# GLA constant loads moved to the GpSimd DMA queue, and the MLA query tile split into separate nope and rope tiles

A Trainium2 kernel in Tile, reviewed for correctness before it was run.

## The reference

~~~python
import jax, jax.numpy as jnp
from jax import lax
import numpy as np
D_MODEL = 2048
BATCH = 1
SEQ = 256
DEPTH = 1
GRID_W = 64
CTX_LEN = 256
EPS = 1e-6
MLA_HEADS = 8
MLA_Q_RANK = 512
MLA_KV_RANK = 512
MLA_NOPE = 128
MLA_ROPE = 64
MLA_V = 128
MLA_QK = MLA_NOPE + MLA_ROPE
MLA_SCALE = MLA_QK ** -0.5
ROPE_THETA = 10000.0
ATTN_BLOCK = 128
SGU_WIDTH = 512
SGU_GROUPS = 4
SGU_GROUP_DIM = SGU_WIDTH // SGU_GROUPS
SGU_CHUNK = 128
GLA_HEADS = 4
GLA_DK = 64
GLA_DV = 128
GLA_GATE_RANK = 16
GLA_GATE_NORM = 16.0
GLA_CHUNK = 64
MIX_WIDTH = MLA_HEADS * MLA_V + SGU_WIDTH + GLA_HEADS * GLA_DV
IN_SPLITS = (MLA_Q_RANK, MLA_KV_RANK, MLA_ROPE,
             SGU_WIDTH, SGU_WIDTH,
             GLA_HEADS * GLA_DK, GLA_HEADS * GLA_DK,
             GLA_HEADS * GLA_DV, GLA_HEADS * GLA_DV,
             GLA_GATE_RANK, GLA_GATE_RANK)
D_IN = sum(IN_SPLITS)
MOE_GROUPS = 4
MOE_PER_GROUP = 4
MOE_EXPERTS = MOE_GROUPS * MOE_PER_GROUP
MOE_TOPK = 2
D_EXPERT = 1024
kernel_name = 'hybrid_mla_sgu_gla_hmoe_dit'
def rmsnorm(x, gain):
    xf = x.astype(jnp.float32)
    y = xf * lax.rsqrt(jnp.mean(xf * xf, axis=-1, keepdims=True) + EPS)
    return (y * gain.astype(jnp.float32)).astype(x.dtype)
def modulate(h, shift, scale):
    return h * (1 + scale) + shift
def split_in(z):
    return jnp.split(z, np.cumsum(IN_SPLITS)[:-1].tolist(), axis=-1)
def axial_rope_tables(n_tokens):
    rows = n_tokens // GRID_W
    row = jnp.repeat(jnp.arange(rows, dtype=jnp.int32), GRID_W)
    col = jnp.tile(jnp.arange(GRID_W, dtype=jnp.int32), rows)
    n_freq = MLA_ROPE // 4
    inv_freq = ROPE_THETA ** (-jnp.arange(n_freq, dtype=jnp.float32) / n_freq)
    ang = jnp.concatenate([row[:, None].astype(jnp.float32) * inv_freq,
                           col[:, None].astype(jnp.float32) * inv_freq], axis=-1)
    return jnp.cos(ang), jnp.sin(ang)
def apply_axial_rope(t, cos, sin):
    n_freq = MLA_ROPE // 4
    def rot(u, c, s):
        u1, u2 = jnp.split(u, 2, axis=-1)
        return jnp.concatenate([u1 * c - u2 * s, u1 * s + u2 * c], axis=-1)
    t_row, t_col = jnp.split(t, 2, axis=-1)
    return jnp.concatenate([rot(t_row, cos[..., :n_freq], sin[..., :n_freq]),
                            rot(t_col, cos[..., n_freq:], sin[..., n_freq:])], axis=-1)
def mla_qkv(c_q, c_kv, k_pe_shared, q_norm, w_uq, kv_norm, w_ukv, q_gain, k_gain, rope):
    B, N, _ = c_q.shape
    q = (rmsnorm(c_q, q_norm) @ w_uq).reshape(B, N, MLA_HEADS, MLA_QK)
    kv = (rmsnorm(c_kv, kv_norm) @ w_ukv).reshape(B, N, MLA_HEADS, MLA_NOPE + MLA_V)
    k_nope, v = jnp.split(kv, [MLA_NOPE], axis=-1)
    k_pe = jnp.broadcast_to(k_pe_shared[:, :, None, :], (B, N, MLA_HEADS, MLA_ROPE))
    k = jnp.concatenate([k_nope, k_pe], axis=-1)
    q = rmsnorm(q, q_gain)
    k = rmsnorm(k, k_gain)
    if rope is not None:
        cos, sin = rope
        q = jnp.concatenate([q[..., :MLA_NOPE], apply_axial_rope(q[..., MLA_NOPE:], cos, sin)], axis=-1)
        k = jnp.concatenate([k[..., :MLA_NOPE], apply_axial_rope(k[..., MLA_NOPE:], cos, sin)], axis=-1)
    return q, k, v
def latent_attention(q, k, v, k_ctx, v_ctx):
    B, S, H, _ = q.shape
    keys = jnp.concatenate([k_ctx, k], axis=1)
    vals = jnp.concatenate([v_ctx, v], axis=1)
    n_blk = S // ATTN_BLOCK
    q_blocks = q.reshape(B, n_blk, ATTN_BLOCK, H, MLA_QK).transpose(1, 0, 2, 3, 4)
    def one_block(qb):
        s = jnp.einsum('bqhd,bkhd->bhqk', qb, keys).astype(jnp.float32) * MLA_SCALE
        p = jax.nn.softmax(s, axis=-1).astype(vals.dtype)
        return jnp.einsum('bhqk,bkhd->bqhd', p, vals)
    o = lax.map(one_block, q_blocks)
    return o.transpose(1, 0, 2, 3, 4).reshape(B, S, H * MLA_V)
def context_attention(q, k, v):
    B, L, H, _ = q.shape
    s = jnp.einsum('bqhd,bkhd->bhqk', q, k).astype(jnp.float32) * MLA_SCALE
    p = jax.nn.softmax(s, axis=-1).astype(v.dtype)
    return jnp.einsum('bhqk,bkhd->bqhd', p, v).reshape(B, L, H * MLA_V)
def spatial_gating(zu, zv, v_gain, w_s, b_s):
    B, N, _ = zu.shape
    shape = (B, N // SGU_CHUNK, SGU_CHUNK, SGU_GROUPS, SGU_GROUP_DIM)
    u = jax.nn.gelu(zu).reshape(shape)
    v = rmsnorm(jax.nn.gelu(zv).reshape(shape), v_gain)
    v = jnp.einsum('gts,bcsgd->bctgd', w_s, v) + b_s.T[:, :, None]
    return (u * v).reshape(B, N, SGU_WIDTH)
def gla_inputs(zq, zk, zv, zg_f, zg_b, wg_f, bg_f, wg_b, bg_b):
    B, N, _ = zq.shape
    q = zq.reshape(B, N, GLA_HEADS, GLA_DK) * GLA_DK ** -0.5
    k = zk.reshape(B, N, GLA_HEADS, GLA_DK)
    v = zv.reshape(B, N, GLA_HEADS, GLA_DV)
    g_f = (jax.nn.log_sigmoid((zg_f @ wg_f + bg_f).astype(jnp.float32)) / GLA_GATE_NORM).reshape(B, N, GLA_HEADS, GLA_DK)
    g_b = (jax.nn.log_sigmoid((zg_b @ wg_b + bg_b).astype(jnp.float32)) / GLA_GATE_NORM).reshape(B, N, GLA_HEADS, GLA_DK)
    return q, k, v, g_f, g_b
def gla_scan(q, k, v, g, s0):
    B, N, H, _ = q.shape
    n_chunk = N // GLA_CHUNK
    def to_chunks(t):
        return t.reshape(B, n_chunk, GLA_CHUNK, H, t.shape[-1]).transpose(1, 0, 3, 2, 4)
    incl = jnp.tril(jnp.ones((GLA_CHUNK, GLA_CHUNK), dtype=bool))[:, :, None]
    def step(S, inp):
        qi, ki, vi, gi = inp
        qf, kf, vf = qi.astype(jnp.float32), ki.astype(jnp.float32), vi.astype(jnp.float32)
        b = jnp.cumsum(gi, axis=2)
        o_inter = jnp.einsum('bhtd,bhde->bhte', qf * jnp.exp(b), S)
        diff = b[:, :, :, None, :] - b[:, :, None, :, :]
        decay = jnp.exp(jnp.where(incl, diff, -jnp.inf))
        a = jnp.einsum('bhtd,bhsd,bhtsd->bhts', qf, kf, decay)
        o = o_inter + jnp.einsum('bhts,bhse->bhte', a, vf)
        b_last = b[:, :, -1:, :]
        S = jnp.exp(b_last[:, :, 0, :])[..., None] * S + jnp.einsum('bhsd,bhse->bhde', kf * jnp.exp(b_last - b), vf)
        return S, o
    S, o = lax.scan(step, s0, (to_chunks(q), to_chunks(k), to_chunks(v), to_chunks(g)))
    o = o.transpose(1, 0, 3, 2, 4).reshape(B, N, H, GLA_DV).astype(v.dtype)
    return o, S
def gla_bidirectional(q, k, v, g_f, g_b, s0_f, s0_b):
    flip = lambda t: jnp.flip(t, axis=1)
    o_f, s_f = gla_scan(q, k, v, g_f, s0_f)
    o_b, s_b = gla_scan(flip(q), flip(k), flip(v), flip(g_b), s0_b)
    return o_f + flip(o_b), s_f, s_b
def gla_final_state(k, v, g):
    G = jnp.cumsum(g, axis=1)
    w = jnp.exp(G[:, -1:] - G)
    return jnp.einsum('bnhd,bnhe->bhde', k.astype(jnp.float32) * w, v.astype(jnp.float32))
def gla_output(o, r, gain):
    B, N = o.shape[:2]
    return rmsnorm(o, gain).reshape(B, N, GLA_HEADS * GLA_DV) * jax.nn.silu(r)
def hier_moe(h, w_group, b_group, w_expert, b_expert, w1, w3, w2):
    g_prob = jax.nn.softmax((h @ w_group + b_group).astype(jnp.float32), axis=-1)
    g_w, g_sel = lax.top_k(g_prob, 1)
    e_logits = (h @ w_expert + b_expert).astype(jnp.float32)
    e_logits = e_logits.reshape(e_logits.shape[:-1] + (MOE_GROUPS, MOE_PER_GROUP))
    e_in = jnp.take_along_axis(e_logits, g_sel[..., None], axis=-2)[..., 0, :]
    e_w, e_sel = lax.top_k(jax.nn.softmax(e_in, axis=-1), MOE_TOPK)
    e_w = e_w / jnp.sum(e_w, axis=-1, keepdims=True)
    expert_id = g_sel * MOE_PER_GROUP + e_sel
    combine = jnp.sum(jax.nn.one_hot(expert_id, MOE_EXPERTS, dtype=jnp.float32)
                      * (g_w * e_w)[..., None], axis=-2).astype(h.dtype)
    out = jnp.zeros_like(h)
    for e in range(MOE_EXPERTS):
        act = jax.nn.silu(h @ w1[e]) * (h @ w3[e])
        out = out + combine[..., e:e + 1] * (act @ w2[e])
    return out
def setup_inputs(seed: int = 0) -> dict:
    key = jax.random.key(seed)
    keys = jax.random.split(key, 40)
    counter = [0]
    def nrm(shape, scale=1.0):
        k = keys[counter[0]]
        counter[0] += 1
        return jax.random.normal(k, shape, jnp.float32) * scale
    def gain(shape):
        return 1.0 + nrm(shape, 0.02)
    D = D_MODEL
    return {
        'x': nrm((BATCH, SEQ, D)),
        'c': nrm((BATCH, D)),
        'ctx': nrm((BATCH, CTX_LEN, D)),
        'c_ctx': nrm((D,)),
        'norm1_g': gain((DEPTH, D)),
        'norm2_g': gain((DEPTH, D)),
        'ada_w': nrm((DEPTH, D, 6 * D), 0.5 * D ** -0.5),
        'ada_b': nrm((DEPTH, 6 * D), 0.02),
        'w_in': nrm((DEPTH, D, D_IN), D ** -0.5),
        'mla_q_norm': gain((DEPTH, MLA_Q_RANK)),
        'mla_w_uq': nrm((DEPTH, MLA_Q_RANK, MLA_HEADS * MLA_QK), MLA_Q_RANK ** -0.5),
        'mla_kv_norm': gain((DEPTH, MLA_KV_RANK)),
        'mla_w_ukv': nrm((DEPTH, MLA_KV_RANK, MLA_HEADS * (MLA_NOPE + MLA_V)), MLA_KV_RANK ** -0.5),
        'mla_q_gain': gain((DEPTH, MLA_QK)),
        'mla_k_gain': gain((DEPTH, MLA_QK)),
        'sgu_norm': gain((DEPTH, SGU_GROUPS, SGU_GROUP_DIM)),
        'sgu_w': nrm((DEPTH, SGU_GROUPS, SGU_CHUNK, SGU_CHUNK), SGU_CHUNK ** -0.5),
        'sgu_b': gain((DEPTH, SGU_GROUPS, SGU_CHUNK)),
        'gla_wg_f': nrm((DEPTH, GLA_GATE_RANK, GLA_HEADS * GLA_DK), GLA_GATE_RANK ** -0.5),
        'gla_bg_f': nrm((DEPTH, GLA_HEADS * GLA_DK), 0.1),
        'gla_wg_b': nrm((DEPTH, GLA_GATE_RANK, GLA_HEADS * GLA_DK), GLA_GATE_RANK ** -0.5),
        'gla_bg_b': nrm((DEPTH, GLA_HEADS * GLA_DK), 0.1),
        'gla_out_norm': gain((DEPTH, GLA_DV)),
        'w_out': nrm((DEPTH, MIX_WIDTH, D), MIX_WIDTH ** -0.5),
        'moe_w_group': nrm((DEPTH, D, MOE_GROUPS), D ** -0.5),
        'moe_b_group': nrm((DEPTH, MOE_GROUPS), 0.01),
        'moe_w_expert': nrm((DEPTH, D, MOE_EXPERTS), D ** -0.5),
        'moe_b_expert': nrm((DEPTH, MOE_EXPERTS), 0.01),
        'moe_w1': nrm((DEPTH, MOE_EXPERTS, D, D_EXPERT), D ** -0.5),
        'moe_w3': nrm((DEPTH, MOE_EXPERTS, D, D_EXPERT), D ** -0.5),
        'moe_w2': nrm((DEPTH, MOE_EXPERTS, D_EXPERT, D), D_EXPERT ** -0.5),
    }
def reference(x, c, ctx, c_ctx, norm1_g, norm2_g, ada_w, ada_b, w_in,
              mla_q_norm, mla_w_uq, mla_kv_norm, mla_w_ukv, mla_q_gain, mla_k_gain,
              sgu_norm, sgu_w, sgu_b,
              gla_wg_f, gla_bg_f, gla_wg_b, gla_bg_b, gla_out_norm,
              w_out, moe_w_group, moe_b_group, moe_w_expert, moe_b_expert, moe_w1, moe_w3, moe_w2):
    B, S, _ = x.shape
    cos, sin = axial_rope_tables(S)
    rope = (cos[:, None, :].astype(x.dtype), sin[:, None, :].astype(x.dtype))
    zero_state = jnp.zeros((B, GLA_HEADS, GLA_DK, GLA_DV), jnp.float32)
    for l in range(DEPTH):
        ctx_out = l < DEPTH - 1
        mod_x = jnp.split((jax.nn.silu(c) @ ada_w[l] + ada_b[l])[:, None, :], 6, axis=-1)
        mod_c = jnp.split((jax.nn.silu(c_ctx) @ ada_w[l] + ada_b[l])[None, None, :], 6, axis=-1)
        h = modulate(rmsnorm(x, norm1_g[l]), mod_x[0], mod_x[1])
        hc = modulate(rmsnorm(ctx, norm1_g[l]), mod_c[0], mod_c[1])
        (cq_x, ckv_x, kpe_x, zu_x, zv_x, gq_x, gk_x, gv_x, gr_x, ggf_x, ggb_x) = split_in(h @ w_in[l])
        (cq_c, ckv_c, kpe_c, zu_c, zv_c, gq_c, gk_c, gv_c, gr_c, ggf_c, ggb_c) = split_in(hc @ w_in[l])
        q_x, k_x, v_x = mla_qkv(cq_x, ckv_x, kpe_x, mla_q_norm[l], mla_w_uq[l], mla_kv_norm[l],
                                mla_w_ukv[l], mla_q_gain[l], mla_k_gain[l], rope)
        q_c, k_c, v_c = mla_qkv(cq_c, ckv_c, kpe_c, mla_q_norm[l], mla_w_uq[l], mla_kv_norm[l],
                                mla_w_ukv[l], mla_q_gain[l], mla_k_gain[l], None)
        a_x = latent_attention(q_x, k_x, v_x, k_c, v_c)
        b_x = spatial_gating(zu_x, zv_x, sgu_norm[l], sgu_w[l], sgu_b[l])
        q_gc, k_gc, v_gc, gf_c, gb_c = gla_inputs(gq_c, gk_c, gv_c, ggf_c, ggb_c,
                                                  gla_wg_f[l], gla_bg_f[l], gla_wg_b[l], gla_bg_b[l])
        if ctx_out:
            o_gc, s_f, s_b = gla_bidirectional(q_gc, k_gc, v_gc, gf_c, gb_c, zero_state, zero_state)
        else:
            s_f = gla_final_state(k_gc, v_gc, gf_c)
            s_b = gla_final_state(jnp.flip(k_gc, axis=1), jnp.flip(v_gc, axis=1), jnp.flip(gb_c, axis=1))
        q_gx, k_gx, v_gx, gf_x, gb_x = gla_inputs(gq_x, gk_x, gv_x, ggf_x, ggb_x,
                                                  gla_wg_f[l], gla_bg_f[l], gla_wg_b[l], gla_bg_b[l])
        o_gx, _, _ = gla_bidirectional(q_gx, k_gx, v_gx, gf_x, gb_x, s_f, s_b)
        c_x = gla_output(o_gx, gr_x, gla_out_norm[l])
        mix_x = jnp.concatenate([a_x, b_x, c_x], axis=-1)
        x = x + mod_x[2] * (mix_x @ w_out[l])
        h2 = modulate(rmsnorm(x, norm2_g[l]), mod_x[3], mod_x[4])
        x = x + mod_x[5] * hier_moe(h2, moe_w_group[l], moe_b_group[l], moe_w_expert[l], moe_b_expert[l],
                                    moe_w1[l], moe_w3[l], moe_w2[l])
        if ctx_out:
            a_c = context_attention(q_c, k_c, v_c)
            b_c = spatial_gating(zu_c, zv_c, sgu_norm[l], sgu_w[l], sgu_b[l])
            c_c = gla_output(o_gc, gr_c, gla_out_norm[l])
            mix_c = jnp.concatenate([a_c, b_c, c_c], axis=-1)
            ctx = ctx + mod_c[2] * (mix_c @ w_out[l])
            h2c = modulate(rmsnorm(ctx, norm2_g[l]), mod_c[3], mod_c[4])
            ctx = ctx + mod_c[5] * hier_moe(h2c, moe_w_group[l], moe_b_group[l], moe_w_expert[l], moe_b_expert[l],
                                            moe_w1[l], moe_w3[l], moe_w2[l])
    return x
_drawn_inputs = setup_inputs
def setup_inputs(seed=0):
    import zlib
    import numpy as np
    out = dict(_drawn_inputs(seed))
    spreads = {}
    factors = {'norm1_g': 5.692,
     'norm2_g': 5.148,
     'ada_b': 2.668,
     'mla_q_norm': 8.0,
     'mla_w_uq': 3.148,
     'mla_kv_norm': 8.0,
     'mla_q_gain': 8.0,
     'mla_k_gain': 8.0,
     'sgu_norm': 8.0,
     'sgu_b': 8.0,
     'gla_wg_f': 3.682,
     'gla_bg_f': 8.0,
     'gla_wg_b': 4.176,
     'gla_bg_b': 8.0,
     'gla_out_norm': 8.0,
     'moe_b_group': 8.0,
     'moe_b_expert': 35.515}
    for name, (base, spread) in spreads.items():
        noise = np.random.default_rng([zlib.crc32(name.encode()), seed]).standard_normal(out[name].shape)
        drawn = base * np.exp(spread * noise) if base else spread * noise
        out[name] = __import__('jax').numpy.asarray(drawn.astype(out[name].dtype))
    for name, factor in factors.items():
        out[name] = (out[name] * factor).astype(out[name].dtype)
    return out
~~~

## The kernel before

This version passed the check below.

Parts that the change does not touch are left out, as marked.

~~~python
import math
from contextlib import ExitStack, nullcontext
import numpy as np
import concourse.bass as bass
import concourse.tile as tile
from concourse import mybir
from concourse.masks import make_identity
F32 = mybir.dt.float32
F32R = mybir.dt.float32r
I32 = mybir.dt.int32
U8 = mybir.dt.uint8
AF = mybir.ActivationFunctionType
OP = mybir.AluOpType
AX = mybir.AxisListType
PSUM = bass.MemoryType.PSUM
D = 2048
KT = 16
SEQ = 256
EPS = 1e-6
HEADS = 8
NQ = 4
KQ = KT // NQ
LV = 7
CAP = 64
GCAP = 128
MLA_SCALE = 192 ** -0.5
X_A = 1088
ZU, ZV, ZL, ZR, ZB = 0, 512, 1024, 1536, 2048
ZQ, ZK, ZG, ZO = 0, 256, 512, 544
CK, CG, CL, CB = 0, 256, 288, 800
LN_EXP_SET = "natural_log_exp_and_others"
# ... lines 32 to 79 left out
class Kern:
    NG = 9
    PLAN = (24, 30, 10, 2, 20, 30, 8)
# ... lines 83 to 88 left out
    def pool(self, **kw):
        if kw.get("space") is None:
            kw["reuse_waits"] = "tile"
        return self.tc.tile_pool(**kw)
    def bank(self, tag, bufs, parts=128, cols=512):
        t = self.ps.tile([128, 512], F32, name="ps" + tag, tag="ps" + tag, bufs=bufs)
# ... lines 95 to 111 left out
    def rstd(self, pool, ssq, n, w, name):
        nc = self.nc
        v = pool.tile([128, w], F32, name=name + "_v")
        y = pool.tile([128, w], F32, name=name + "_y")
        t = pool.tile([128, w], F32, name=name + "_t")
# ... lines 117 to 124 left out
    def place(self):
        pool = self.ring[-1 if self.chunks % 5 in (1, 3) else 0]
        self.chunks += 1
        return pool.tile([128, 1024], F32, name="raw", tag="raw")
    def part(self, src, cols, k0, nk, pools=None):
# ... lines 130 to 133 left out
        hi = hip.tile([128, 1024], F32R, name="hi", tag="hi")
        lo = lop.tile([128, 1024], F32R, name="lo", tag="lo")
# ... lines 136 to 152 left out
    def setup(self):
        nc, tc, T = self.nc, self.tc, self.T
        P = self.es.enter_context
        self.cp = P(self.pool(name="const", bufs=1))
        self.ps = P(self.pool(name="ps", bufs=1, space=PSUM))
        self.cw_dram = P(self.pool(name="dram", bufs=1, space=bass.MemoryType.DRAM)).tile([128, 2, 16], F32, name="cw_dram")
        cp = self.cp
        self.ident = cp.tile([128, 128], F32, name="ident")
        make_identity(nc, self.ident)
        self.ones = cp.tile([128, 128], F32, name="ones")
        nc.gpsimd.memset(self.ones, 1.0)
        self.sc = cp.tile([128, 32], F32, name="sc")
        self.cw = cp.tile([128, 2, 16], F32, name="cw")
        self.mod2 = cp.tile([128, 2, KT], F32, name="mod2")
        nc.scalar.preload_act_table_set(LN_EXP_SET)
    def front_pools(self, es):
        P = es.enter_context
# ... lines 170 to 175 left out
    def phase1(self):
        nc, tc, T = self.nc, self.tc, self.T
        zA = self.xz.tile([128, 2, D], F32, name="zA", tag="z").rearrange("p a c -> p (a c)")
# ... lines 179 to 181 left out
        self.zxB = self.zB.tile([128, 2, ZB], F32, name="zxB", tag="zb")
        self.zR_guard = self.pool(name="zR", bufs=1, side="right")
        self.zR = self.zR_guard.__enter__()
        self.zxR = self.zR.tile([128, 2, ZO], F32, name="zxR")
        with ExitStack() as ph, ExitStack() as p1:
            zC = ph.enter_context(self.pool(name="zC", bufs=1, side="right"))
            self.zcB = zC.tile([128, 2, CB], F32, name="zcB")
# ... lines 189 to 192 left out
            crow = ip.tile([32, 128], F32, name="crow")
            vrow = ip.tile([59, 128], F32, name="vrow")
# ... lines 195 to 199 left out
            self.xs = [self.hp.tile([128, 4, 1024], F32, name="xs0", tag="h3"), ip.tile([128, 4, 1024], F32, name="xs1")]
            self.h_new = lambda q: (ip if q == 0 else self.hp).tile([128, 2, KQ, 512], F32R, name=f"hT{q}", tag=f"h{q}")
# ... lines 202 to 210 left out
            col = self.col = self.cp.tile([128, 139], F32, name="col")
# ... lines 212 to 222 left out
            e = sp.tile([128, 32], F32, name="sil_e")
# ... lines 224 to 227 left out
            mt = self.maccp.tile([128, 1024], F32, name="macc", tag="macc")
# ... lines 229 to 232 left out
            ssq = sp.tile([128, 2, 4], F32, name="ssq")
# ... lines 234 to 278 left out
    def ada1(self, f0, nf):
        nc = self.nc
        T = self.T
# ... lines 282 to 301 left out
        def copies():
            nc.scalar.activation(self.s4, st["ps"], AF.Copy)
        def cols():
            cps = self.B()
            md = st["md"] = self.sp.tile([128, 2, 8, 2], F32, name="md", bufs=2)[:, :, :nf]
            for j in range(4):
                nc.tensor.transpose(cps[:, j * 128:(j + 1) * 128], self.s4[:, j * 128:(j + 1) * 128], self.ident)
            cv = cps.rearrange("p (j s i v) -> p s i j v", j=4, s=2, i=2)[:, :, :, :, 0:2]
            for sec in range(2):
# ... lines 311 to 318 left out
        def hcol(j):
            def f():
# ... lines 321 to 326 left out
                for i in range(4):
                    nc.tensor.transpose(tp[:, i * 128:(i + 1) * 128], self.xs[k // 8][:, i, k % 8 * 128:(k % 8 + 1) * 128], self.ident)
                full = self.sp.tile([128, 512], F32, name="hfull", bufs=2)
                md = st["md"]
# ... lines 331 to 337 left out
    CH = [[([(2368, 2624), (3648, 3680)], ("zxR", ZK), ("zcB", CK)), ([(2624, 3136)], ("zxB", ZL), ("zcB", CL)),
# ... lines 339 to 341 left out
    def w_in_steps(self, k0, k1, chunk):
# ... lines 343 to 348 left out
        def part(kk):
            def f():
# ... lines 351 to 354 left out
                for t in range(nt):
# ... lines 356 to 363 left out
                    if kk + n == k1:
                        name, c = xd if t < 2 else cd
                        dst = getattr(self, name)[:, t % 2, c:c + w]
                        if k0 == 0:
                            nc.scalar.activation(dst, acc[t][:, :w], AF.Copy)
                        else:
                            nc.vector.tensor_tensor(dst, acc[t][:, :w], dst, op=OP.add)
            return f
        return [part(kk) for kk in range(k0, k1, per)]
    def ada2_steps(self, sec, acc_fn, fin, bias):
        nc = self.nc
        T = self.T
# ... lines 376 to 392 left out
    def row_fin(self, acc, h, bank=None):
        nc = self.nc
        for j in range(2):
            a = (bank or self.A)()
            s = slice(j * 512, (j + 1) * 512)
            nc.tensor.matmul(a, self.ones, acc[:, s], start=True, stop=True)
            nc.scalar.activation(acc[:, s], a, AF.Copy)
    def col_fin(self, which):
        def f(acc, h):
# ... lines 402 to 413 left out
    def bias_row(self, pool, name, sec):
        r = pool.tile([128, D], F32, name=name)
        self.nc.gpsimd.memset(r, 0.0)
        self.nc.gpsimd.dma_start(r[0:1], self.T["ada_b"][0:1, sec * D:(sec + 1) * D])
        return r
    def make_fills(self):
        def row(name):
            return lambda h: getattr(self, name)[:, h * 1024:(h + 1) * 1024]
        acc = lambda h: self.maccp.tile([128, 1024], F32, name="macc", tag="macc")
# ... lines 423 to 426 left out
        steps = scale2 + gate2 + gate1 + shift2
        self.fill = [[steps.pop(0) for _ in range(n)] for n in self.PLAN] + [steps]
    def fills(self):
        return self.fill.pop(0)
    def bcast(self, ap, n):
        return bass.AP(tensor=ap.tensor, offset=ap.offset, ap=[[0, 128], [1, n]])
    def mixer_consts(self, wp):
        nc = self.nc
        T = self.T
        sw = wp.tile([128, LV, 128], F32, name="sgw", tag="W", bufs=2)[:, :4]
        nc.gpsimd.dma_start(sw, T["sgu_w"][0].rearrange("g t s -> t g s"))
        tab = wp.tile([128, LV, 128], F32, name="tab", tag="qw").rearrange("p a b -> p (a b)")
        rope, gq = tab[:, :256].rearrange("p (t a e) -> p t a e", t=2, a=2), tab[:, 256:320]
        nc.gpsimd.dma_start(rope, T["k_rope"].rearrange("(t p) a e -> p t a e", p=128))
        nc.gpsimd.dma_start(gq, self.bcast(T["mla_q_gain"][0, 128:192], 64))
        sb = tab[:4, 320:448]
        nc.gpsimd.dma_start(sb, T["sgu_b"][0])
        rq = self.rq = self.zR.tile([128, 2, 2, 64], F32, name="rq")
        self.sbT = self.zR.tile([128, 4], F32, name="sgbT")
        def turn():
            tp = self.B()
            for g in range(4):
                nc.tensor.transpose(tp[:, g * 128:(g + 1) * 128], sw[:, g], self.ident)
            nc.vector.tensor_copy(self.swT.rearrange("p a b -> p (a b)"), tp)
            bt = self.B()
            nc.tensor.transpose(bt[:, :4], sb, self.ident[:4, :4])
            nc.vector.tensor_copy(self.sbT, bt[:, :4])
            v = lambda a: a.rearrange("p (r u f) -> p r u f", r=2, u=2)
            for t in range(2):
                nc.vector.tensor_tensor(rq[:, t, 0], rope[:, t, 0], gq, op=OP.mult)
                for u in range(2):
                    nc.vector.tensor_tensor(v(rq[:, t, 1])[:, :, u], v(rope[:, t, 1])[:, :, u], v(gq)[:, :, 1 - u], op=OP.mult)
        return turn
    def sgu_steps(self, kp, wp):
        nc = self.nc
        gn = kp.tile([128, 512], F32, name="sgn")
        nc.gpsimd.dma_start(gn, self.bcast(self.T["sgu_norm"][0], 512))
        def acts():
            z = [self.zxB[:, t, ZU:ZU + 1024] for t in range(2)], [self.zxB[:, t, ZR:ZR + 512] for t in range(2)]
# ... lines 466 to 472 left out
        def norm():
            ssq = wp.tile([128, 8], F32, name="sg_ssq")
            z = [self.zxB[:, t, ZV + g * 128:ZV + (g + 1) * 128] for t in range(2) for g in range(4)]
            sq = wp.tile([128, 512], F32, name="sq5", tag="t2", bufs=3)
            for i in range(8):
                nc.scalar.activation(sq[:, :128], z[i], AF.Square, accum_out=ssq[:, i:i + 1])
            r = self.rstd(wp, ssq, 128, 8, "sg_r")
            for i in range(8):
                nc.scalar.activation(z[i], z[i], AF.Copy, scale=r[:, i:i + 1])
            for t in range(2):
                z = self.zxB[:, t, ZV:ZV + 512]
# ... lines 484 to 494 left out
    def to_mix(self, kt, z, c0, col=None):
        tp = self.B()
        for t in range(2):
            self.nc.tensor.transpose(tp[:, t * 128:(t + 1) * 128], z[:, t, c0:c0 + 128], self.ident)
        self.mix_put(kt, tp[:, :256], col)
    def mix_put(self, kt, ps, col=None):
# ... lines 501 to 505 left out
    def gla_steps(self, kp, wp):
        nc = self.nc
        T = self.T
        st = {}
        Q0, K0, V0, G0 = ZQ, ZK, ZL, ZG
        def prep():
            tri = kp.tile([128, 4, 128], F32, name="tri")
            nc.scalar.dma_start(tri, T["k_tri"])
            levw = wp.tile([128, LV, 128], F32, name="levw", tag="W", bufs=2)
            nc.scalar.dma_start(levw, T["k_lev"])
            lev = kp.tile([128, LV, 128], F32R, name="lev")
            nc.gpsimd.tensor_copy(lev, levw)
            qm = kp.tile([128, LV, 128], F32, name="qm")
            nc.scalar.dma_start(qm, T["k_qm"])
            sel = kp.tile([128, LV + 1, 128], U8, name="sel")
            selw = wp.tile([128, LV, 128], F32, name="selw", tag="qw")
            nc.scalar.dma_start(selw, T["k_sel"])
            nc.gpsimd.tensor_copy(sel[:, :LV], selw)
            nc.gpsimd.tensor_copy(sel[:, LV], self.ident)
            wg = kp.tile([33, 4, 2, 64], F32, name="wg")
            nc.gpsimd.memset(wg, 0.0)
            for d, (w, b) in enumerate((("gla_wg_f", "gla_bg_f"), ("gla_wg_b", "gla_bg_b"))):
                nc.scalar.dma_start(wg[16 * d:16 * d + 16, :, d], T[w][0].rearrange("r (h e) -> r h e", h=4))
                nc.scalar.dma_start(wg[32:33, :, d], T[b][0:1].rearrange("r (h e) -> r h e", h=4))
            st.update(tri=tri, lev=lev, qm=qm, sel=sel, wg=wg)
            st["S"] = [kp.tile([128, 4, 128], F32, name=f"S{i}") for i in range(2)]
        def low_rank():
            zg = kp.tile([33, 1 + 512], F32, name="zg")
            nc.gpsimd.memset(zg, 0.0)
            nc.gpsimd.memset(zg[32:33], 1.0)
            tp = self.B()
            for t in range(2):
                nc.tensor.transpose(tp[:32, t * 128:(t + 1) * 128], self.zxR[:, t, G0:G0 + 32], self.ident)
                nc.tensor.transpose(tp[:32, (2 + t) * 128:(3 + t) * 128], self.zcB[:, t, CG:CG + 32], self.ident)
            nc.vector.tensor_copy(zg[:32, 1:], tp[:32])
            st.update(zg=zg)
        def logsig(out, ps, n):
            a = wp.tile([128, 512], F32, name="ls_a", tag="s2", bufs=2)
# ... lines 544 to 546 left out
            nc.vector.scalar_tensor_tensor(out, ps, 0.0, a[:, :n], op0=OP.min, op1=OP.subtract)
        wgf = lambda: st["wg"].rearrange("p h d e -> p (h d e)")
        def gates(t):
            p = self.C()
            nc.tensor.matmul(p, st["zg"][:, 1 + t * 128:1 + (t + 1) * 128], wgf(), start=True, stop=True)
            g = wp.tile([128, 4, 2, 64], F32, name="g", bufs=2)
            logsig(g.rearrange("p h d e -> p (h d e)"), p, 512)
            return g
        def kstate(t, g, k, extra):
            p = self.C()
            p4 = p.rearrange("p (h d e) -> p h d e", h=4, d=2)
            ke = wp.tile([128, 4, 2, 64], F32, name="ke")
            for d in range(2):
                seq = [(st["tri"][:, 2 + d], g)]
                if extra is not None and extra[0] == d:
                    seq.append((self.ones, extra[1]))
# ... lines 563 to 570 left out
        def ctx_state():
            g = [gates(2), gates(3)]
            S = [st["S"][i].rearrange("p h e -> p (h e)") for i in range(2)]
            for t in range(2):
# ... lines 575 to 580 left out
                if t == 0:
                    nc.scalar.activation(S[0], p, AF.Copy)
                else:
                    nc.vector.tensor_tensor(S[0], S[0], p, op=OP.add)
                    nc.scalar.activation(S[1], S[0], AF.Copy)
        def states():
            for t in range(2):
# ... lines 588 to 592 left out
                tot = wp.tile([128, 4], F32, name="tot", bufs=2)
# ... lines 594 to 600 left out
                S = st["S"][1 - t]
# ... lines 602 to 604 left out
        def tile_in(t):
            def f():
# ... lines 607 to 609 left out
                gs = wp.tile([128, 4, 2, 64], F32, name="gs", tag="s2", bufs=2)
                logsig(gs.rearrange("p h d e -> p (h d e)"), p, 512)
                nc.scalar.activation(gs[:, :, 0], g[:, :, 0], AF.Copy)
                gh = wp.tile([128, 4, 128], F32R, name="gh")
                gl = wp.tile([128, 4, 128], F32R, name="gl")
# ... lines 615 to 619 left out
                for d in range(2):
                    nc.tensor.matmul(p4[:, :, d], st["tri"][:, d], g[:, :, d], start=True, stop=True, skip_group_check=True)
                qe = wp.tile([128, 4, 2, 64], F32, name="qe", tag="s2", bufs=2)
                self.exp(qe.rearrange("p h d e -> p (h d e)"), pb, AF.Exp, scale=1.0 / 16)
# ... lines 624 to 628 left out
                for h in range(4):
                    nc.tensor.transpose(tp[:, h * 128:(h + 1) * 128], qe[:, h].rearrange("p d e -> p (d e)"), self.ident)
                qeT = wp.tile([128, 4, 128], F32, name="qeT")
                nc.scalar.activation(fl(qeT), tp, AF.Copy)
                st["qeT", t] = qeT
                for nm, c0 in (("k2", K0), ("q2", Q0)):
                    z = self.zxR[:, t, c0:c0 + 256].rearrange("p (h e) -> p h e", h=4)
                    d2 = wp.tile([128, 4, 2, 64], F32, name="dup", tag="s2", bufs=2)
                    for d in range(2):
                        nc.scalar.activation(d2[:, :, d], z, AF.Copy)
                    tp = self.B()
                    for h in range(4):
                        nc.tensor.transpose(tp[:, h * 128:(h + 1) * 128], d2[:, h].rearrange("p d e -> p (d e)"), self.ident)
                    r = wp.tile([128, 4, 128], F32, name=nm)
                    nc.scalar.activation(fl(r), tp, AF.Copy)
                    st[nm, t] = r
            return f
        def intra(t, h):
            def f():
                gs, k2, q2 = st["gs", t], st["k2", t][:, h], st["q2", t][:, h]
                if h == 0:
                    st["at"] = wp.tile([128, 4, 128], F32, name="at")
                at = st["at"]
                W = wp.tile([128, LV, 128], F32, name="W", bufs=2)
# ... lines 653 to 659 left out
                qw = wp.tile([128, LV, 128], F32, name="qw")
                nc.vector.tensor_tensor(qw, W, st["qm"], op=OP.mult)
                nc.vector.tensor_tensor(qw, qw, q2[:, None, :].to_broadcast([128, LV, 128]), op=OP.mult)
                nc.vector.tensor_tensor(W, W, k2[:, None, :].to_broadcast([128, LV, 128]), op=OP.mult)
                for half in range(2):
# ... lines 665 to 669 left out
                    for i in range(4):
                        l = half * 4 + i
                        if l == 0:
                            nc.scalar.activation(at[:, h], a[:, 0:128], AF.Copy)
                        else:
                            nc.vector.copy_predicated(at[:, h], st["sel"][:, l], a[:, i * 128:(i + 1) * 128])
                if h == 3:
                    o = self.B()
                    S = st["S"][t]
                    for hh in range(4):
# ... lines 680 to 682 left out
                        nc.tensor.matmul(oo, st["qeT", t][:, hh], S[:, hh], start=False, stop=True, skip_group_check=True)
                    nc.scalar.activation(self.zxR[:, t, Q0:Q0 + 512], o, AF.Copy)
            return f
        return [prep, low_rank, ctx_state, states] + [f for t in range(2) for f in [tile_in(t)] + [intra(t, h) for h in range(4)]]
    def gla_fin(self, wp):
        nc = self.nc
        def fin(t):
            def f():
                o = self.zxR[:, t, ZQ:ZQ + 512]
                sq = wp.tile([128, 512], F32, name="sq5", tag="t2", bufs=3)
                ssq = wp.tile([128, 4], F32, name="g_ssq", bufs=2)
                for h in range(4):
                    nc.scalar.activation(sq[:, :128], o[:, h * 128:(h + 1) * 128], AF.Square, accum_out=ssq[:, h:h + 1])
                r = self.rstd(wp, ssq, 128, 4, f"g_r{t}")
                for h in range(4):
                    oh = o[:, h * 128:(h + 1) * 128]
                    nc.scalar.activation(oh, oh, AF.Copy, scale=r[:, h:h + 1])
                nc.vector.tensor_tensor(o, o, self.zxB[:, t, ZR:ZR + 512], op=OP.mult)
            return f
        return [fin(0), fin(1)]
    def latents(self, wp):
        nc = self.nc
        ssq = wp.tile([128, 6], F32, name="l_ssq")
# ... lines 706 to 708 left out
        for i, z in enumerate(src):
            scr = wp.tile([128, 512], F32, name="l_scr", tag="s2", bufs=2)
            nc.scalar.activation(scr, z, AF.Square, accum_out=ssq[:, i:i + 1])
        r = self.rstd(wp, ssq, 512, 6, "l_r")
        for i, z in enumerate(src):
            nc.vector.tensor_scalar(z, z, r[:, i:i + 1], None, op0=OP.mult)
    def mla_steps(self, lp, wp):
        nc = self.nc
        T = self.T
        st = {}
        def prep():
            tab = wp.tile([128, 512], F32, name="tab", tag="t2", bufs=3)
            rope, gk = tab[:, :256].rearrange("p (t a e) -> p t a e", t=2, a=2), tab[:, 256:320]
            nc.gpsimd.dma_start(rope, T["k_rope"].rearrange("(t p) a e -> p t a e", p=128))
            nc.gpsimd.dma_start(gk, self.bcast(T["mla_k_gain"][0, 128:192], 64))
            kr = lp.tile([128, 4, 64], F32, name="kr")
            for i in range(4):
                z = self.zxA[:, i, 1024:1088] if i < 2 else self.zcA[:, i - 2, 512:576]
                nc.vector.tensor_copy(kr[:, i], z)
            sq = wp.tile([128, 4, 64], F32, name="kr_sq", tag="t2", bufs=3)
            nc.vector.tensor_tensor(sq, kr, kr, op=OP.mult)
            st["pe_ssq"] = lp.tile([128, 4], F32, name="pe_ssq")
            nc.vector.tensor_reduce(st["pe_ssq"], sq, axis=AX.X, op=OP.add)
            nc.vector.tensor_tensor(kr, kr, gk[:, None, :].to_broadcast([128, 4, 64]), op=OP.mult)
            for t in range(2):
                rot(kr[:, t:t + 1], rope[:, t], 1)
            st["kr"] = kr
        def turn(nm, k):
            zs, c0, n = {"cq": (self.lat[:2], 80, 256), "ckv": (self.lat[2:], 84, 512)}[nm]
            def f():
                if k == 0:
                    st[nm] = [lp.tile([128, 4, n], F32R, name=nm + p) for p in "hl"]
                tp = self.B()
                for i, z in enumerate(zs):
                    nc.tensor.transpose(tp[:, i * 128:(i + 1) * 128], z[:, k * 128:(k + 1) * 128], self.ident)
                hi, lo = st[nm]
                self.split_scaled(hi[:, k], lo[:, k], tp[:, :n], c0 + k)
            return f
        def rot(pe, cs, n):
            v = lambda a: a.rearrange("p h (r u f) -> p h r u f", r=2, u=2)
            b = wp.tile([128, n, 64], F32, name="rot_b", bufs=2)
            bv, pv = v(b), v(pe)
            sv = v(cs[:, 1:2])
            for u in range(2):
                nc.vector.tensor_tensor(bv[:, :, :, u], pv[:, :, :, 1 - u], sv[:, :, :, u].to_broadcast([128, n, 2, 16]), op=OP.mult)
            nc.vector.tensor_tensor(pe, pe, cs[:, 0:1].to_broadcast([128, n, 64]), op=OP.mult)
            nc.vector.tensor_tensor(pe, pe, b, op=OP.add)
        def queries(j):
            def mm():
                wh, wl = self.stream(T["mla_w_uq"][0], j * 384, (j + 1) * 384, 0, 4)
                hi, lo = st["cq"]
                ssq = wp.tile([128, 2, 2], F32, name="q_ssq", bufs=2)
                qg = wp.tile([128, 2, 2, 192], F32, name="qg")
                for t in range(2):
                    a = self.A()
                    i = 0
                    for xw, ww in ((hi, wh), (lo, wh), (hi, wl)):
                        for k in range(4):
                            nc.tensor.matmul(a[:, :384], xw[:, k, t * 128:(t + 1) * 128], ww[k], start=(i == 0), stop=(i == 11))
                            i += 1
                    av = a[:, :384].rearrange("p (h e) -> p h e", h=2)
                    nc.scalar.activation(qg[:, t], av, AF.Copy)
                    for h in range(2):
                        sq = wp.tile([128, 192], F32, name="q_sq", tag="t2", bufs=3)
                        nc.scalar.activation(sq, av[:, h], AF.Square, accum_out=ssq[:, t, h:h + 1])
                st["q", j] = qg, ssq
            def post():
                qg, ssq = st.pop(("q", j))
                r = self.rstd(wp, ssq.rearrange("p t h -> p (t h)"), 192, 4, "q_r")
                st["r", j] = wp.tile([128, 4], F32, name="q_rs", bufs=2)
                nc.vector.tensor_scalar(st["r", j], r, MLA_SCALE, None, op0=OP.mult)
                for t in range(2):
                    rot(qg[:, t, :, 128:192], self.rq[:, t], 2)
                qT = wp.tile([128, 2, 256], F32, name="qT", bufs=2)
                tp = self.B()
                for h in range(2):
                    for t in range(2):
                        o = h * 256 + t * 128
                        nc.tensor.transpose(tp[:, o:o + 128], qg[:, t, h, 0:128], self.ident)
                nc.scalar.activation(qT.rearrange("p h t -> p (h t)"), tp, AF.Copy, scale=self.col[:, 104:105])
                pe = wp.tile([128, 2, 2, 64], F32, name="q_pe")
                nc.gpsimd.tensor_copy(pe, qg[:, :, :, 128:192])
                qp = wp.tile([128, 256], F32, name="qp", bufs=2)
                tp = self.B()
                for t in range(2):
                    nc.tensor.transpose(tp[:, t * 128:(t + 1) * 128], pe[:, t].rearrange("p h e -> p (h e)"), self.ident)
                nc.scalar.activation(qp, tp[:, :256], AF.Copy)
                st["qT", j], st["qp", j] = qT, qp
            return mm, post
        def keys(j):
            def mm():
                wh, wl = self.stream(T["mla_w_ukv"][0], j * 512, (j + 1) * 512, 0, 4)
                hi, lo = st["ckv"]
                kn = wp.tile([128, 4, 2, 128], F32, name="kn")
                vv = wp.tile([128, 4, 2, 128], F32, name="v", bufs=2)
                ssq = wp.tile([128, 4, 2], F32, name="k_ssq", bufs=2)
                for t in range(4):
                    a = self.A()
                    i = 0
                    for xw, ww in ((hi, wh), (lo, wh), (hi, wl)):
                        for k in range(4):
                            nc.tensor.matmul(a, xw[:, k, t * 128:(t + 1) * 128], ww[k], start=(i == 0), stop=(i == 11))
                            i += 1
                    av = a.rearrange("p (h w e) -> p h w e", h=2, w=2)
                    nc.scalar.activation(kn[:, t], av[:, :, 0], AF.Copy)
                    nc.scalar.activation(vv[:, t], av[:, :, 1], AF.Copy)
                    for h in range(2):
                        sq = wp.tile([128, 128], F32, name="k_sq", tag="t2", bufs=3)
                        nc.scalar.activation(sq, av[:, h, 0], AF.Square, accum_out=ssq[:, t, h:h + 1])
                st["k", j] = kn, vv, ssq
            def post():
                kn, vv, ssq = st.pop(("k", j))
                nc.vector.tensor_tensor(ssq, ssq, st["pe_ssq"][:, :, None].to_broadcast([128, 4, 2]), op=OP.add)
                r = self.rstd(wp, ssq.rearrange("p t h -> p (t h)"), 192, 8, "k_r")
                k8 = kn.rearrange("p t h e -> p (t h) e")
                nc.vector.tensor_tensor(k8, k8, r[:, :, None].to_broadcast([128, 8, 128]), op=OP.mult)
                kpe = wp.tile([128, 4, 2, 64], F32, name="kpe")
                nc.vector.tensor_tensor(kpe, st["kr"][:, :, None, :].to_broadcast([128, 4, 2, 64]),
                                        r.rearrange("p (t h) -> p t h", t=4)[:, :, :, None].to_broadcast([128, 4, 2, 64]), op=OP.mult)
                kT = wp.tile([128, 2, 512], F32, name="kT", bufs=2)
                for h in range(2):
                    tp = self.B()
                    for t in range(4):
                        nc.tensor.transpose(tp[:, t * 128:(t + 1) * 128], kn[:, t, h], self.ident)
                    nc.scalar.activation(kT[:, h], tp, AF.Copy, scale=self.col[:, 105:106])
                kp = wp.tile([128, 512], F32, name="kp", bufs=2)
                tp = self.B()
                for t in range(4):
                    nc.tensor.transpose(tp[:, t * 128:(t + 1) * 128], kpe[:, t].rearrange("p h e -> p (h e)"), self.ident)
                nc.scalar.activation(kp, tp, AF.Copy)
                st["kT", j], st["kp", j], st["v", j] = kT, kp, vv
            return mm, post
        def attend(j, h):
            def f():
                qT, qp, kT, kp, v = (st[n, j] for n in ("qT", "qp", "kT", "kp", "v"))
                PT = wp.tile([128, 4, 256], F32, name="PT", bufs=2)
                e = slice(64 * h, 64 * h + 64)
                for t in range(2):
# ... lines 847 to 850 left out
                    mx = wp.tile([128, 3], F32, name="mx", bufs=4)
# ... lines 852 to 854 left out
                    p = wp.tile([128, 512], F32, name="P", tag="t2", bufs=3)
                    self.exp(p, s, AF.Exp, scale=r, bias=mx[:, 1:2], accum_out=mx[:, 2:3])
                    nc.vector.reciprocal(mx[:, 0:1], mx[:, 2:3])
                    nc.scalar.activation(p, p, AF.Copy, scale=mx[:, 0:1])
                    tp = self.B()
                    for k in range(4):
                        nc.tensor.transpose(tp[:, k * 128:(k + 1) * 128], p[:, k * 128:(k + 1) * 128], self.ident)
                    nc.scalar.activation(PT[:, :, ts], tp.rearrange("p (k q) -> p k q", k=4), AF.Copy)
                o = self.A()
                for k in range(4):
# ... lines 865 to 869 left out
    def phase3(self):
        with ExitStack() as p3:
# ... lines 872 to 882 left out
            self.x1 = self.xz.tile([128, 2, D], F32, name="x1", tag="z")
            m = self.zB.tile([128, 2, 8, 256], F32R, name="m0", tag="zb")
# ... lines 885 to 903 left out
    def out_first(self, j):
        return lambda: [self.nc.scalar.activation(self.x1[:, t, j * 512:(j + 1) * 512], self.oacc[j, 1][t], AF.Copy) for t in range(2)]
    def phase4(self, wp, kp, keep):
        nc = self.nc
        T = self.T
        x1 = self.x1
        wr = kp.tile([128, KT, 20], F32, name="wr")
# ... lines 911 to 914 left out
        rb = kp.tile([128, 20], F32, name="rb")
        nc.scalar.dma_start(rb[:, 0:4], self.bcast(T["moe_b_group"][0], 4))
        nc.scalar.dma_start(rb[:, 4:20], self.bcast(T["moe_b_expert"][0], 16))
        wr0, wr = wr, kp.tile([128, KT, 20], F32, name="wrg")
        nc.vector.tensor_tensor(wr, wr0, self.mod2[:, 1, :, None].to_broadcast([128, KT, 20]), op=OP.mult)
        tri = wp.tile([128, 512], F32, name="tri3", tag="t2", bufs=3)
        nc.scalar.dma_start(tri[:, :128], T["k_tri"][:, 3])
        nc.gpsimd.tensor_copy(self.before, tri[:, :128])
        lg = kp.tile([128, 2, 20], F32, name="lg")
        ssq = kp.tile([128, 2, 4], F32, name="x1_ssq")
        lacc = kp.tile([128, 2, 20], F32, name="lacc")
        TT = nc.vector.tensor_tensor
        old = {}
        def load(j):
            def f():
                old[j] = self.rawp.tile([128, 1024], F32, name="raw", tag="raw").rearrange("p (t c) -> p t c", t=2)
# ... lines 931 to 938 left out
        def gate2_sum(i):
            a, s = self.A(), slice(i * 512, (i + 1) * 512)
            ordered(nc.tensor.matmul(a, self.ones, self.gate2[:, s], start=True, stop=True))
            return lambda: nc.scalar.activation(self.gate2[:, s], a, AF.Copy)
        def rows(j, pin=False):
            cs = slice(j * 512, (j + 1) * 512)
            for t in range(2):
# ... lines 946 to 950 left out
                else:
                    g = wp.tile([128, 512], F32, name="wo_t", tag="t2", bufs=3)
# ... lines 953 to 955 left out
            for t in range(2):
                pin_ = ordered if pin else lambda i: i
                scr = wp.tile([128, 512], F32, name="wo_s", tag="t2", bufs=3)
                pin_(nc.scalar.activation(scr, x1[:, t, cs], AF.Square, accum_out=ssq[:, t, j:j + 1]))
                tp = self.C()
                for k in range(4):
                    pin_(nc.tensor.transpose(tp[:, k * 128:(k + 1) * 128], pairs(x1[:, t, cs])[:, k // 2, k % 2], self.ident))
                xT.append(wp.tile([128, 4, 128], F32, name="x1T", bufs=2))
                pin_(nc.scalar.activation(xT[t].rearrange("p a b -> p (a b)"), tp, AF.Copy))
                if pin and t == 0:
                    sums = [gate2_sum(0)]
# ... lines 967 to 990 left out
        def shift():
            pr = wp.tile([128, 512], F32, name="wrs", tag="t2", bufs=3)[:, :20 * KT].rearrange("p (k e) -> p k e", e=20)
            nc.vector.tensor_tensor(pr, wr0, self.mod2[:, 0, :, None].to_broadcast([128, KT, 20]), op=OP.mult)
            sm = kp.tile([128, 20], F32, name="wrs_sum")
# ... lines 995 to 1008 left out
        s2 = kp.tile([128, 2], F32, name="x1_s2")
        nc.vector.tensor_reduce(s2, ssq, axis=AX.X, op=OP.add)
        self.r2 = self.rstd(keep, s2, D, 2, "x1_r")
        with self.tc.issue_after(self.last_exp.ins):
# ... lines 1013 to 1018 left out
    def moe_consts(self, keep):
        nc = self.nc
        slots = self.slots = keep.tile([128, 128], F32, name="slots")
        nc.gpsimd.iota(slots, pattern=[[1, 128]], base=0, channel_multiplier=0, allow_small_or_imprecise_dtypes=True)
        tid = self.tid = keep.tile([128, 2, 2], F32, name="tid")
        nc.gpsimd.memset(tid, 1.0)
        for t in range(2):
            nc.gpsimd.iota(tid[:, t, 0:1], pattern=[[0, 1]], base=t * 128, channel_multiplier=1, allow_small_or_imprecise_dtypes=True)
        none = self.none = keep.tile([128, 1], F32, name="none")
        nc.gpsimd.iota(none, pattern=[[0, 1]], base=SEQ, channel_multiplier=1, allow_small_or_imprecise_dtypes=True)
        self.earlier = keep.tile([128, 4, 4], F32, name="earlier")
        nc.gpsimd.iota(self.earlier, pattern=[[1, 4], [-1, 4]], base=0, channel_multiplier=0, allow_small_or_imprecise_dtypes=True)
        nc.vector.tensor_scalar(self.earlier, self.earlier, 0.0, None, op0=OP.is_gt)
        self.onesr = keep.tile([128, 128], F32R, name="onesr")
        nc.gpsimd.tensor_copy(self.onesr, self.ones)
        self.before = keep.tile([128, 128], F32R, name="before")
    def select(self, g, es=range(4)):
        if es[0] == 0:
            self.Sr[g] = self.selp.tile([128, 2, 4, CAP], F32, name="Sr")
# ... lines 1038 to 1043 left out
    def route(self, lg, kp, keep):
        nc = self.nc
        TT = nc.vector.tensor_tensor
        new = lambda shape, name: kp.tile([128] + shape, F32, name="rt_" + name)
# ... lines 1048 to 1059 left out
        al = kp.tile([128, 2, 20], F32R, name="rt_all")
# ... lines 1061 to 1070 left out
        pos = self.pos = keep.tile([128, 2, 20], F32, name="pos")
# ... lines 1072 to 1076 left out
    def weights(self, lg, kp, rank, one, og, x, al, av, mm, new):
        nc = self.nc
        TT = nc.vector.tensor_tensor
# ... lines 1080 to 1113 left out
        self.flag = self.keep.tile([128, 1], I32, name="flag")
        nc.vector.tensor_scalar(self.flag, over, 0.0, None, op0=OP.is_gt)
        nc.gpsimd.dma_start(self.cw_dram, self.cw)
    def chunk(self):
# ... lines 1118 to 1120 left out
        return pool.tile([128, 2048], F32, name="mraw", tag="mraw")
# ... lines 1122 to 1137 left out
    def moe(self, keep, es):
        nc, tc, T = self.nc, self.tc, self.T
        x1 = self.x1
        P = es.enter_context
# ... lines 1142 to 1145 left out
        TT = nc.vector.tensor_tensor
# ... lines 1147 to 1149 left out
        def gather(pr, c):
            if c == 0:
                st["xT", pr] = xp.tile([128, KT, 2, CAP], F32, name="xT")
# ... lines 1153 to 1163 left out
        def marks(g):
            S = st["S"] = wp.tile([128, 2, 4, 2, CAP], F32, name="S")
            G = st["G"] = wp.tile([128, 2, GCAP], F32, name="G")
# ... lines 1167 to 1171 left out
        def places(g):
            S, G = st["S"], st["G"]
            W = st["W"] = wp.tile([128, 4, GCAP], F32, name="W")
            for e in range(4):
                Gc = wp.tile([128, 2, GCAP], F32, name="Gc", bufs=4)
# ... lines 1177 to 1185 left out
            fi = wp.tile([128, 1], F32, name="fi")
# ... lines 1187 to 1190 left out
            for j in range(2):
                st["idx"].append(wp.tile([128, 1], I32, name=f"idx{j}"))
# ... lines 1193 to 1208 left out
        def act(x):
            a = st["act"] = wp.tile([CAP, 1024], F32, name="act")
            for h in range(2):
                s = wp.tile([CAP, 512], F32, name="silu", bufs=2)
                act_op(s, st["U"][h][:CAP], AF.Silu)
                TT(a[:, h * 512:(h + 1) * 512], s, st["U"][h][CAP:], op=OP.mult)
        def turn(f0):
# ... lines 1216 to 1218 left out
            if h == 0:
                st["aT"] = wp.tile([128, 8, CAP], F32, name="aT", bufs=2)
# ... lines 1221 to 1229 left out
        def down(x):
            Z = st["Z"] = [self.A() for _ in range(4)]
            st["zs"] = wp.tile([128, D], F32, name="zs")
# ... lines 1233 to 1240 left out
        def down_last(x):
            Z = st["Z"] = [self.A() for _ in range(4)]
            st["zs"] = wp.tile([128, D], F32, name="zs")
# ... lines 1244 to 1256 left out
        def combine(x, js=range(4)):
            for j in js:
                p = self.B()
                mm(p, st["W"][:, x % 4], st["zs"][:, j * 512:(j + 1) * 512], start=True, stop=True)
                if x % 4 == 0:
                    if j % 2 == 0:
                        s = wp.tile([128, 1024], F32, name="stage", bufs=2)
# ... lines 1264 to 1310 left out
    def dense(self):
# ... lines 1312 to 1315 left out
        with tc.If(fl > 0), ExitStack() as es:
            P = es.enter_context
            kp = P(self.pool(name="dk", bufs=1))
            wp = P(self.pool(name="dw", bufs=2))
            hT = kp.tile([128, KT, SEQ], F32, name="d_hT")
            Y = kp.tile([128, 2, D], F32, name="d_Y")
            for t in range(2):
                xr = wp.tile([128, D], F32, name="d_xr")
# ... lines 1324 to 1330 left out
            with tc.For_i(0, 16, 1) as e:
                cw = wp.tile([128, 2, 1], F32, name="d_cw")
                nc.sync.dma_start(cw, self.cw_dram[:, :, bass.ds(e, 1)])
                for f in range(8):
                    fs = slice(f * 128, (f + 1) * 128)
                    ab = []
                    for w in ("moe_w1", "moe_w3"):
                        wt = wp.tile([128, KT, 128], F32, name="d_" + w)
# ... lines 1339 to 1345 left out
                    s = wp.tile([128, SEQ], F32, name="d_s")
                    nc.scalar.activation(s, ab[0][:, :SEQ], AF.Silu)
                    nc.vector.tensor_tensor(s, s, ab[1][:, :SEQ], op=OP.mult)
                    w2 = wp.tile([128, D], F32, name="d_w2")
# ... lines 1350 to 1360 left out
    def run(self):
        tc = self.tc
        with self.es:
# ... lines 1364 to 1375 left out
            self.mix = [None, (mp.tile([128, 8, 256], F32R, name="mh1"), mp.tile([128, 8, 256], F32R, name="ml1"))]
# ... lines 1377 to 1394 left out
_INS = ["x", "c", "ctx", "c_ctx", "norm1_g", "norm2_g", "ada_w", "ada_b", "w_in", "mla_q_norm", "mla_w_uq",
# ... lines 1396 to 1398 left out
def kernel(**inputs):
# ... lines 1400 to 1405 left out
    for n, a in feed.items():
        arrays[f"in_{n}_dram"] = a
        T[n] = nc.dram_tensor(f"in_{n}_dram", a.shape, mybir.dt.from_np(a.dtype), kind="ExternalInput").ap()
    out = nc.dram_tensor("out_0_dram", (SEQ, D), F32, kind="ExternalOutput").ap()
# ... lines 1410 to 1414 left out
~~~

## The change

The change takes work off the ScalarE queue and shortens the query path of the mixer phase. The seven constant and gate-weight loads in the GLA `prep` step are issued from GpSimd instead of ScalarE. In `queries`, the projection is evacuated from PSUM straight into a 128-wide nope tile and a contiguous 64-wide rope tile. The rotation then runs in place on the rope tile and the transposes read it directly, which removes the GpSimd copy that used to gather the rope columns.

~~~diff
--- before.py
+++ after.py
@@ -509,25 +509,25 @@
         st = {}
         Q0, K0, V0, G0 = ZQ, ZK, ZL, ZG
         def prep():
             tri = kp.tile([128, 4, 128], F32, name="tri")
-            nc.scalar.dma_start(tri, T["k_tri"])
+            nc.gpsimd.dma_start(tri, T["k_tri"])
             levw = wp.tile([128, LV, 128], F32, name="levw", tag="W", bufs=2)
-            nc.scalar.dma_start(levw, T["k_lev"])
+            nc.gpsimd.dma_start(levw, T["k_lev"])
             lev = kp.tile([128, LV, 128], F32R, name="lev")
             nc.gpsimd.tensor_copy(lev, levw)
             qm = kp.tile([128, LV, 128], F32, name="qm")
-            nc.scalar.dma_start(qm, T["k_qm"])
+            nc.gpsimd.dma_start(qm, T["k_qm"])
             sel = kp.tile([128, LV + 1, 128], U8, name="sel")
             selw = wp.tile([128, LV, 128], F32, name="selw", tag="qw")
-            nc.scalar.dma_start(selw, T["k_sel"])
+            nc.gpsimd.dma_start(selw, T["k_sel"])
             nc.gpsimd.tensor_copy(sel[:, :LV], selw)
             nc.gpsimd.tensor_copy(sel[:, LV], self.ident)
             wg = kp.tile([33, 4, 2, 64], F32, name="wg")
             nc.gpsimd.memset(wg, 0.0)
             for d, (w, b) in enumerate((("gla_wg_f", "gla_bg_f"), ("gla_wg_b", "gla_bg_b"))):
-                nc.scalar.dma_start(wg[16 * d:16 * d + 16, :, d], T[w][0].rearrange("r (h e) -> r h e", h=4))
-                nc.scalar.dma_start(wg[32:33, :, d], T[b][0:1].rearrange("r (h e) -> r h e", h=4))
+                nc.gpsimd.dma_start(wg[16 * d:16 * d + 16, :, d], T[w][0].rearrange("r (h e) -> r h e", h=4))
+                nc.gpsimd.dma_start(wg[32:33, :, d], T[b][0:1].rearrange("r (h e) -> r h e", h=4))
             st.update(tri=tri, lev=lev, qm=qm, sel=sel, wg=wg)
             st["S"] = [kp.tile([128, 4, 128], F32, name=f"S{i}") for i in range(2)]
         def low_rank():
             zg = kp.tile([33, 1 + 512], F32, name="zg")
@@ -757,38 +757,38 @@
             def mm():
                 wh, wl = self.stream(T["mla_w_uq"][0], j * 384, (j + 1) * 384, 0, 4)
                 hi, lo = st["cq"]
                 ssq = wp.tile([128, 2, 2], F32, name="q_ssq", bufs=2)
-                qg = wp.tile([128, 2, 2, 192], F32, name="qg")
+                qn = wp.tile([128, 2, 2, 128], F32, name="qg")
+                pe = wp.tile([128, 2, 2, 64], F32, name="q_pe")
                 for t in range(2):
                     a = self.A()
                     i = 0
                     for xw, ww in ((hi, wh), (lo, wh), (hi, wl)):
                         for k in range(4):
                             nc.tensor.matmul(a[:, :384], xw[:, k, t * 128:(t + 1) * 128], ww[k], start=(i == 0), stop=(i == 11))
                             i += 1
                     av = a[:, :384].rearrange("p (h e) -> p h e", h=2)
-                    nc.scalar.activation(qg[:, t], av, AF.Copy)
+                    nc.scalar.activation(qn[:, t], av[:, :, 0:128], AF.Copy)
+                    nc.scalar.activation(pe[:, t], av[:, :, 128:192], AF.Copy)
                     for h in range(2):
                         sq = wp.tile([128, 192], F32, name="q_sq", tag="t2", bufs=3)
                         nc.scalar.activation(sq, av[:, h], AF.Square, accum_out=ssq[:, t, h:h + 1])
-                st["q", j] = qg, ssq
+                st["q", j] = qn, pe, ssq
             def post():
-                qg, ssq = st.pop(("q", j))
+                qn, pe, ssq = st.pop(("q", j))
                 r = self.rstd(wp, ssq.rearrange("p t h -> p (t h)"), 192, 4, "q_r")
                 st["r", j] = wp.tile([128, 4], F32, name="q_rs", bufs=2)
                 nc.vector.tensor_scalar(st["r", j], r, MLA_SCALE, None, op0=OP.mult)
                 for t in range(2):
-                    rot(qg[:, t, :, 128:192], self.rq[:, t], 2)
+                    rot(pe[:, t], self.rq[:, t], 2)
                 qT = wp.tile([128, 2, 256], F32, name="qT", bufs=2)
                 tp = self.B()
                 for h in range(2):
                     for t in range(2):
                         o = h * 256 + t * 128
-                        nc.tensor.transpose(tp[:, o:o + 128], qg[:, t, h, 0:128], self.ident)
+                        nc.tensor.transpose(tp[:, o:o + 128], qn[:, t, h], self.ident)
                 nc.scalar.activation(qT.rearrange("p h t -> p (h t)"), tp, AF.Copy, scale=self.col[:, 104:105])
-                pe = wp.tile([128, 2, 2, 64], F32, name="q_pe")
-                nc.gpsimd.tensor_copy(pe, qg[:, :, :, 128:192])
                 qp = wp.tile([128, 256], F32, name="qp", bufs=2)
                 tp = self.B()
                 for t in range(2):
                     nc.tensor.transpose(tp[:, t * 128:(t + 1) * 128], pe[:, t].rearrange("p h e -> p (h e)"), self.ident)
~~~

## The check

The check is the build for the chip, then a run in the instruction-level simulator with its race detector on. The run must end, and the outputs must be finite and agree with the reference within bounds. The ways it can end:

A. it passes
B. a data race: two accesses to the same memory (SBUF, PSUM or DRAM) that nothing orders, a PSUM bank conflict among them
C. a semaphore race: a wait that different increments can meet, or an increment or clear that is not ordered with a wait and can change what the wait sees
D. deadlock or hang: instructions wait on each other for ever, whether the build finds the cycle, the simulator stops, or the run times out
E. NaN or inf turns up in an output or on the way
F. wrong values: finite, but they differ from the reference by more than the check allows
G. a read of memory that was never written or still holds another tile's data, or an access out of bounds
H. the build refuses the kernel: no space, an operand or instruction that the hardware rules do not allow, or a check of the builder such as low-precision accumulation
I. the chip stops the program with an error

## The review, before the run

**Lifetime of the rope tile (most risk).** `pe` used to be created in `post`; it is now written in `mm` by `nc.scalar.activation(pe[:, t], av[:, :, 128:192], AF.Copy)`. The write for j+1 must wait for the last reader of j, which is the pair of TensorE transposes at the end of `post(j)`.

The tile tagged `qg` already had this form: written in `mm`, last read in `post`, with the pool's default buffer count. Whatever trace order of `mm(j+1)` and `post(j)` worked for `qg` has the same shape for `q_pe`. The one new edge is that `pe(j+1)` waits for the second `self.B()` tile of `post(j)`, where `qg` needed the first plus the GpSimd copy. Nothing in `post(j)` reads a product of `mm(j+1)`, and `mm` takes only `self.A()` banks, so no cycle closes.

**Order on `pe`.** ScalarE writes both t halves. VectorE rotates in place through `rot(pe[:, t], self.rq[:, t], 2)`, and TensorE reads `pe[:, t].rearrange("p h e -> p (h e)")`. All accesses go through one tracked tile, so Tile places the waits. No reader of the old wide tile is left: the nope transposes now read `qn[:, t, h]`.

**Shapes.**
- `av` is [128, 2, 192]. Slices 0:128 and 128:192 match `qn[:, t]` at [128, 2, 128] and `pe[:, t]` at [128, 2, 64].
- Both t trips fill both tiles completely, so nothing unwritten is read.
- In `rot`, "p h (r u f)" splits 64 into 2·2·16, as before, now over a contiguous row.
- The transposes read 2·64 = 128 columns in the same (h, e) order as the removed copy produced.

**Numerics.** Both evacuations are plain F32 copies. The square sums still read the full 192 columns of `av[:, h]` in PSUM. Gain, scale and rotation are unchanged, so the values should be identical.

**PSUM bank A.** The two copies and the squares all run on ScalarE and read the bank after its stop matmul. Reuse of the bank waits for the last of them. No second engine joins.

**Space.** `qg` falls from 768 to 512 floats per partition and `q_pe` stays at 256. The work pool shrinks by 1 KiB per buffer.

**Moved loads.** No load casts: the destinations are the same F32 tiles that the ScalarE queue, which cannot cast, filled before. The Trainium skill, in "DMA: Bandwidth & Descriptors", allows plain copies from GpSimd. The largest is 128 rows of 3584 bytes, and the gate weights are 16×4 runs of 256 bytes, far from a descriptor limit.

**`wg`.** `nc.gpsimd.memset(wg, 0.0)` is now followed by DMAs issued from the same engine. The DMAs overlap it on one tracked tile, so they wait for the memset. `bias_row` uses exactly this pair, memset then `self.nc.gpsimd.dma_start(r[0:1], ...)`, in the version that passed. The four destinations (rows 0–15, 16–31, and row 32 for each d) do not overlap.

**`levw` and `selw`.** `levw` shares tag `W` (two slots) with `sgw`; `selw` shares `qw` with `tab`. `prep` comes before `mixer_consts` in the code, so the TensorE and VectorE readers of `sgw` and `tab` in `turn` come later. Any wait of these DMAs now holds the GpSimd queue instead of ScalarE's. `turn` contains no GpSimd instruction, and its own loads are issued from GpSimd later, in `mixer_consts`; the loads of `levw` and `selw` do not wait for it, so no cycle closes there. The GpSimd copies into `lev` and `sel` wait on DMA completion through the tracked tile.

**Least trust.** The step order of phase 3 is not shown, so the place to watch is the slot wait of `q_pe` across `mm(j+1)` and `post(j)`, together with GpSimd stalling on `selw`. Both reduce to orders that the earlier version already satisfied.

A 0.93, B 0.01, C 0.01, D 0.025, E 0.002, F 0.008, G 0.005, H 0.008, I 0.002

Forecast: A

## The result

The version passed the check. It also gave the right result on a Trainium2 chip.

## Which parts matter

Each of these was run through the same check:

- the change without its part at lines 513 to 515 (from `nc.scalar.dma_start(tri, T["k_tri"])`) of the kernel before: passed the check
- the change without its part at lines 519 to 522 (from `nc.scalar.dma_start(qm, T["k_qm"])`) of the kernel before: passed the check

## Why

**Rope tile `pe`.** Its first write moved from `post` to `mm`, so where j+1 reuses the slot of j, its copy may not land before the transposes of j have read it. Tile tracks this through tag `q_pe`: the slot is released only after every accessor of the earlier tile.

The tile tagged `qg` already lived this way in the passing version. It was written in `mm` and last read in `post`, with the same pool default for its buffers. The new wait therefore joins the same two steps as one that already closed; its last reader is new. In the old code `qg` was held until the four nope transposes and `nc.gpsimd.tensor_copy(pe, qg[:, :, :, 128:192])` had read it. Now `pe` is held until the two rope transposes have read it.

**Order inside one j.** ScalarE writes `pe` in two copies, and VectorE rotates it in place through `rot(pe[:, t], self.rq[:, t], 2)`. TensorE then reads `pe[:, t].rearrange("p h e -> p (h e)")`. All three use one tracked tile in this code order, so Tile places the waits. Had the rotation been written below these transposes, the keys would have met unrotated queries: finite but wrong (not run).

**Numbers.** The square sum still reads `av[:, h]`, all 192 columns, in PSUM. It is taken before the rotation, as in the reference, which normalises first. Narrowing it to the 128 nope columns would have looked natural next to the split and would have given a wrong norm (not run). Over the two t trips, each of the two copies covers all t and h of its tile, and (h, e) order gives the same 2·64 = 128 columns as the removed copy did.

**`wg`.** The tile holds zeros that no load writes: rows 0–15 at d=1 and rows 16–31 at d=0. `nc.gpsimd.memset(wg, 0.0)` supplies them, and the DMAs overwrite the rest.

The memset and the loads now come from one engine, and the overlap on the tile still produces a wait. `bias_row` has the same pair on GpSimd in the earlier passing version. With the memset placed after the loads, the gate weights would have been zero (not run).

**`levw` and `selw`.** They take slots of tags `W` and `qw`, which `sgw` and `tab` use too; `W` has two slots. The readers of those two tiles are in `turn`, which issues only TensorE and VectorE work. Its own loads are issued on GpSimd after these, in `mixer_consts`. The loads of `levw` and `selw` come first in the code, so they wait for no reader in `turn`, and no cycle closes there.

**Casts.** The same destinations were filled from the ScalarE queue before. The Trainium skill, in "DMA: Bandwidth & Descriptors", ties casts to the GpSimd path. Loads that were legal from ScalarE therefore did not cast, and plain copies are allowed on either path.

**What the runs decide.** The version passed the check and was right on the chip. Leaving `tri` and `levw` on ScalarE passed, and so did leaving `qm` and `selw` there. Neither group has to move for the check to pass, and mixed queues work too.

**What they do not settle.** No run isolates the query split or the four gate-weight loads. The order in which the mixer steps are traced, and the pool's default buffer count, lie in left-out lines. No timing is shown, so nothing here says whether the change is faster.

## On a chip

The chip run gave the right result, so values are not open for that run; time is. The Trainium skill, in "SBUF — State Buffer", says that descriptor generation for DMAs issued from GpSimd is held up while VectorE runs a 2-port mode, so the moved loads may be delayed on the chip; no timing is shown.

## The review in hindsight

The forecast was right. The step that decided it was the comparison of `q_pe` with `qg`: "The tile tagged `qg` already had this form: written in `mm`, last read in `post`". It set the new lifetime beside one that the earlier pass had already exercised, with a different last reader. The use of `bias_row` as a precedent for memset followed by a GpSimd DMA closed the `wg` question in the same way.

Two small flaws remain. "`pe(j+1)` waits for the second `self.B()` tile of `post(j)`" is loosely put: the direct wait is for the transposes that read `pe`, and these need that bank to write into. The paragraph under The change counts "seven" loads and the review did not correct it, but `tri`, `levw`, `qm` and `selw` plus two loads in each of two loop trips make eight.

## What to carry to other kernels

When a tile's first write moves to an earlier step, look for a tile that already spans the same two steps with the same buffer count. If one passed, compare what differs: the last reader, its engine, and the banks or tiles that this reader itself waits for. When loads move to another engine's queue, check at least three things: that the new queue may do what each load does (a cast needs GpSimd, a plain DMA transpose needs Sync or Scalar), that a memset of the same tile comes first in the code, and that nothing the slot's earlier readers need is issued behind the load in that queue.
